# A change to a kernel

A Trainium2 kernel in Tile. Each change is traced through the code before it is run; then its result is given, and at the end why.

## The inputs

From the reference program:

~~~python
D_MODEL = 1024
BATCH = 1
SEQ = 1024
DEPTH = 2
RNN_WIDTH = 1024
RNN_BLOCKS = 16
RNN_CONV = 4
LRU_C = 8.0
NSA_HEADS = 16
NSA_KV_HEADS = 4
HEAD_DIM = 64
GQA_REP = NSA_HEADS // NSA_KV_HEADS
CMP_BLOCK = 32
CMP_STRIDE = 16
CMP_HIDDEN = 128
SLC_BLOCK = 64
SLC_TOPK = 4
WINDOW = 256
Q_CHUNK = 64
FORCE_BONUS = 1.0e4
ROPE_THETA = 500000.0
ROPE_DIM = HEAD_DIM // 4
SC_WIDTH = D_MODEL
SC_CONV = 3
D_FF = 2816
FFN_CONV = 3
EPS = 1e-6
NEG = -1e30
AB_SPLITS = (RNN_WIDTH, RNN_WIDTH, NSA_HEADS * HEAD_DIM) + (NSA_KV_HEADS * HEAD_DIM,) * 6 + (3 * NSA_HEADS,)
AB_IN = sum(AB_SPLITS)
AB_MIX = RNN_WIDTH + NSA_HEADS * HEAD_DIM
kernel_name = 'hybrid_rglru_nsa_shortconv_trunk'
~~~

The reference program's inputs, by name, type and shape:

~~~text
x: float32 [1, 1024, 1024]
c: float32 [1, 1024]
mod_w: float32 [2, 1024, 6144]
mod_b: float32 [2, 6144]
norm_mix_pre: float32 [2, 1024]
norm_mix_post: float32 [2, 1024]
norm_ffn_pre: float32 [2, 1024]
norm_ffn_post: float32 [2, 1024]
ab_w_in: float32 [1, 1024, 4656]
ab_conv_w: float32 [1, 4, 1024]
ab_conv_b: float32 [1, 1024]
lru_w_r: float32 [1, 16, 64, 64]
lru_b_r: float32 [1, 1024]
lru_w_i: float32 [1, 16, 64, 64]
lru_b_i: float32 [1, 1024]
lru_lam: float32 [1, 1024]
cmp_pe_k: float32 [1, 32, 64]
cmp_pe_v: float32 [1, 32, 64]
cmp_wk1: float32 [1, 2048, 128]
cmp_wk2: float32 [1, 128, 64]
cmp_wv1: float32 [1, 2048, 128]
cmp_wv2: float32 [1, 128, 64]
ab_w_out: float32 [1, 2048, 1024]
sc_w_in: float32 [1, 1024, 3072]
sc_conv_w: float32 [1, 3, 1024]
sc_conv_b: float32 [1, 1024]
sc_w_out: float32 [1, 1024, 1024]
ffn_w_gate: float32 [2, 1024, 2816]
ffn_w_up: float32 [2, 1024, 2816]
ffn_conv_w: float32 [2, 3, 2816]
ffn_conv_b: float32 [2, 2816]
ffn_w_down: float32 [2, 2816, 1024]
~~~

## The kernel

This version passes the check below. Parts that the changes do not touch are left out, as marked.

~~~python
import math
from contextlib import ExitStack
import itertools
import numpy as np
import concourse.bass as bass
import concourse.tile as tile
from concourse import mybir
from concourse._compat import with_exitstack
import concourse._compat as _compat
def _warn_once_fixed(msg, *args, **kwargs):
    kwargs.pop("level", None)
    pass
_compat.warn_once_per_call_stack = _warn_once_fixed
_compat.log.warn_once_per_call_stack = _warn_once_fixed
try:
    import concourse.bass as _b
    _b.log.warn_once_per_call_stack = _warn_once_fixed
except Exception:
    pass
FT = mybir.dt.float32
FR = mybir.dt.float32r
BF = mybir.dt.bfloat16
AF = mybir.ActivationFunctionType
OP = mybir.AluOpType
AX = mybir.AxisListType
PSUM = bass.MemoryType.PSUM
DRAM = bass.MemoryType.DRAM
T = 1024
D = 1024
NT = 8
NH = 16
NG = 4
HD = 64
FF = 2816
NF = FF // 128
NCMP = 64
NBLK = 16
NEG = -1e30
LRU_C = 8.0
EPS = 1e-6
def _col_layout():
    lay, off = {}, 0
    for name, n in (("c", 8), ("mod_b0", 48), ("mod_b1", 48),
                    ("mix_pre0", 8), ("mix_pre1", 8), ("mix_post0", 8), ("mix_post1", 8),
                    ("ffn_pre0", 8), ("ffn_pre1", 8), ("ffn_post0", 8), ("ffn_post1", 8),
                    ("ab_cw", 32), ("ab_cb", 8), ("b_r", 8), ("b_i", 8), ("lam", 8),
                    ("pe_k", 16), ("pe_v", 16), ("sc_cw", 24), ("sc_cb", 8),
                    ("ffn_cw0", 66), ("ffn_cw1", 66), ("ffn_cb0", 22), ("ffn_cb1", 22),
                    ("ident", 128), ("wk2", 128), ("wv2", 64),
                    ("tkc", 96), ("rst", 96), ("cmask", 512), ("win", 384)):
        lay[name] = (off, n)
        off += n
    return lay, off
COL, NCOL = _col_layout()
N_SMALL, N_MID = COL["wk2"][0], COL["win"][0]
def _unit_order():
    order = []
    def mod(i, *vs):
        return [("mod", i, v, k) for v in vs for k in range(8)]
    for k in range(8):
        order += [("modk", k, h) for h in range(2)]
        order += [("ab", j) for j, after in zip((24, 25, 36), (0, 1, 2)) if after == k]
    later = mod(0, 2, 4, 3)
    ab = [("ab", 28), ("ab", 29), ("k1", 0), ("k1", 1)]
    ab += [("ab", j) for j in (26, 27, 32)] + [("v1", 0), ("v1", 1)]
    ab += [("ab", j) for j in (33, 16, 17, 18, 19, 20, 21, 22, 23, 34, 35)]
    ab += [("ab", 0), ("ab", 8)]
    for j in range(7):
        ab += [("ab", j + 1), ("lru", j), ("ab", 9 + j)]
    ab += [("lru", 7), ("ab", 30), ("ab", 31)]
    for n, u in enumerate(ab):
        order.append(u)
        if u[0] == "ab" and later and n > 0:
            order.append(later.pop(0))
    order.extend(later)
    for g in range(4):
        order += [("abo", 2 * g), ("abo", 2 * g + 1), ("abo", 8 + 2 * g), ("abo", 9 + 2 * g)]
    def ffn(i, mods):
        for c in range(NF // 2 + 1):
            if c < NF // 2:
                for f in (2 * c, 2 * c + 1):
                    order.extend([("fg", i, f), ("fu", i, f)])
                    if mods and f > 1:
                        order.append(mods.pop(0))
            if c == NF // 2:
                order.extend(mods)
                order.extend(("fd", i, f) for f in range(NF - 4, NF))
            elif 0 < c < NF // 2 - 1:
                order.extend([("fd", i, 2 * c - 2), ("fd", i, 2 * c - 1)])
                if mods:
                    order.append(mods.pop(0))
    ffn(0, mod(0, 5) + mod(1, 1, 0))
    mods = mod(1, 2, 4, 3)
    for c in range(5):
        if c < 4:
            for j in (2 * c, 2 * c + 1):
                for k in (1, 2, 0):
                    order.append(("sc", 8 * k + j))
                    if mods:
                        order.append(mods.pop(0))
        if c in (1, 2):
            order.extend([("sco", 2 * c - 2), ("sco", 2 * c - 1)])
        if c == 4:
            order.extend(("sco", j) for j in range(4, 8))
    ffn(1, mod(1, 5))
    return order
UNITS = _unit_order()
GATES = ("ab", 36)
N_FIRST = 19
def _is_raw(u):
    return u[0] in ("mod", "modk", "lru")
def _is_mod(u):
    return u[0] == "mod"
class K:
    def __init__(self, ctx, tc, aps, stop_after=None, dbg=None):
        self.ctx, self.tc, self.nc = ctx, tc, tc.nc
        self.aps = aps
        self.stop_after = stop_after
        self.dbg = dbg or {}
    def pool(self, name, bufs=1, **kw):
        return self.tc.tile_pool(name=name, bufs=bufs, reuse_waits="tile", **kw)
    def col(self, name, j=0, n=1):
        o = COL[name][0] + j
        return self.colt[:, o:o + n]
    def pool_sub(self, out, a, b):
        self.nc.gpsimd.tensor_tensor(out, a, b, op=OP.subtract)
    def pool_add(self, out, a, b):
        self.nc.gpsimd.tensor_tensor(out, a, b, op=OP.add)
    def w_init(self, ns, nw):
        self.ns, self.nw = ns, nw
        self.w_next = 0
        self.w_st, self.w_hl = {}, {}
        self.w_dma_n, self.w_cap = 0, len(UNITS)
        self.w_done = set()
        self.w_split_n = 0
        self.w_used = set()
        self.mod_due = []
    def w_first(self, i):
        return i < N_FIRST and i % (self.n0 + self.ns) < self.n0
    def w_room(self):
        i = self.w_dma_n
        same = [k for k in range(i) if self.w_first(k) == self.w_first(i)]
        n = self.n0 if self.w_first(i) else self.ns
        return len(same) < n or same[-n] in self.w_done
    def w_pump(self, ahead):
        upto = min(len(UNITS), self.w_next + ahead)
        while True:
            moved = False
            while self.w_dma_n < min(len(UNITS), self.w_cap) and self.w_room():
                i = self.w_dma_n
                if self.w_first(i):
                    st = self.p_w0.tile([128, 1024], FT, name="w_st0", bufs=self.n0)
                else:
                    st = self.p_w.tile([128, 1024], FT, name="w_st", bufs=self.ns)
                n = 256 if UNITS[i][0] == "lru" else 1024
                self.nc.sync.dma_start(st[:, :n], self.aps["wu"][i][:, :n])
                self.w_st[i] = st
                self.w_dma_n += 1
                moved = True
            while self.w_split_n < upto and self.w_split_n < self.w_dma_n:
                i = self.w_split_n
                if _is_raw(UNITS[i]):
                    self.w_split_n += 1
                    moved = True
                    continue
                prev = [k for k in range(i) if not _is_raw(UNITS[k])]
                if len(prev) >= self.nw and prev[-self.nw] not in self.w_used:
                    break
                hi = self.p_w.tile([128, 1024], FR, name="w_hi", bufs=self.nw)
                lo = self.p_w.tile([128, 1024], FR, name="w_lo", bufs=self.nw)
                st = self.w_st.pop(i)
                if UNITS[i] == GATES:
                    h3, s3 = (x.rearrange("p (k n) -> p k n", n=128) for x in (hi, st))
                    self.nc.scalar.copy(h3[:, :, :64], s3[:, :, :64])
                    self.pool_sub(h3[:, :, 64:], s3[:, :, :64], h3[:, :, :64].bitcast(FT))
                    self.w_hl[i] = h3
                    self.w_done.add(i)
                    self.w_split_n += 1
                    moved = True
                    continue
                self.nc.scalar.copy(hi, st)
                for c in (slice(0, 512), slice(512, 1024)):
                    self.pool_sub(lo[:, c], st[:, c], hi[:, c].bitcast(FT))
                self.w_hl[i] = (hi.rearrange("p (k n) -> p k n", n=128), lo.rearrange("p (k n) -> p k n", n=128))
                self.w_done.add(i)
                self.w_split_n += 1
                moved = True
            if not moved:
                return
    def w_get(self, want, ahead=3):
        i = self.w_next
        assert UNITS[i] == want, (UNITS[i], want)
        self.w_pump(1)
        self.w_next += 1
        self.w_pump(ahead)
        if _is_raw(UNITS[i]):
            return i, self.w_st[i]
        assert i in self.w_hl, (i, want)
        return i, self.w_hl[i]
    def w_free(self, i, pump=0):
        if _is_raw(UNITS[i]):
            self.w_done.add(i)
            self.w_st.pop(i)
        else:
            self.w_hl.pop(i)
        self.w_used.add(i)
        if pump:
            self.w_pump(pump)
    def mod_unit(self, i, v, k):
        nc = self.nc
        ui, st = self.w_get(("mod", i, v, k))
        if k == 0:
            self.macc = self.new_macc(v)
            nc.vector.tensor_scalar(self.macc, st, self.cact[:, 0:1], None, op0=OP.mult)
        else:
            nc.vector.scalar_tensor_tensor(self.macc, st, self.cact[:, k:k + 1], self.macc, op0=OP.mult, op1=OP.add)
        self.w_free(ui)
        if k == 7:
            macc = self.macc
            def columns():
                m = self.psbig().rearrange("p a (b n) -> p (a b) n", n=128)
                for j in range(8):
                    nc.tensor.transpose(m[:, j, :], macc[:, j * 128:(j + 1) * 128], self.ident)
                mc = self.modc[:, i, v * 8:v * 8 + 8]
                nc.vector.tensor_reduce(mc, m, axis=AX.X, op=OP.add)
                nc.vector.tensor_tensor(mc, mc, self.col(f"mod_b{i}", v * 8, 8), op=OP.add)
            self.mod_due.append(columns)
    def mods_here(self, limit=99):
        n = 0
        while n < limit and self.w_next < len(UNITS) and _is_mod(UNITS[self.w_next]):
            self.mod_unit(*UNITS[self.w_next][1:])
            n += 1
            if n % 8 == 5 and self.mod_due:
                self.mod_due.pop()()
        if self.mod_due:
            self.mod_due.pop()()
    def mod_col(self, gain, i, v):
        c = self.p_sm.tile([128, 8], FT, name="rowc", bufs=2)
        self.nc.vector.scalar_tensor_tensor(c, self.modc[:, i, v * 8:v * 8 + 8], 1.0, self.col(gain, 0, 8), op0=OP.add, op1=OP.mult)
        return c
    def row(self, out, gain, i, v):
        nc = self.nc
        c = self.mod_col(gain, i, v)
        for h in range(2):
            ps = self.ps1()
            for k in range(4):
                nc.tensor.transpose(ps[:, k * 128:(k + 1) * 128], c[:, 4 * h + k:4 * h + k + 1].to_broadcast([128, 128]), self.ident)
            nc.scalar.copy(out[:, h * 512:(h + 1) * 512], ps)
    def rstd(self, x, junk):
        nc = self.nc
        v = self.p_sm.tile([128, 1], FT, name="rs_v", bufs=8)
        nc.scalar.activation(junk, x, AF.Square, accum_out=v)
        nc.vector.tensor_scalar(v, v, 1.0 / D, EPS, op0=OP.mult, op1=OP.add)
        r = self.p_sm.tile([128, 1], FT, name="rs_r", bufs=8)
        nc.gpsimd.tensor_tensor(r, v, self.mhalf, op=OP.pow)
        return r
    def bnd1(self, tt, rowG, src, dst, x, last=False):
        nc = self.nc
        s = slice(tt * 128, (tt + 1) * 128)
        nc.sync.dma_start(x, src[s, :])
        y = self.y[:, tt, :]
        r = self.rstd(y, self.junk())
        nc.vector.tensor_tensor(y, y, rowG, op=OP.mult)
        nc.vector.scalar_tensor_tensor(x, y, r, x, op0=OP.mult, op1=OP.add)
        nc.sync.dma_start(dst[s, :], x)
        if not last:
            r = self.rstd(x, self.junk())
            nc.scalar.activation(y, x, AF.Copy, scale=r)
        return r
    def hold(self, ws, r):
        t = self.p_sm.tile([128, 1], FT, name="hold", bufs=2)
        for hi, lo in ws:
            self.nc.gpsimd.tensor_tensor(t, hi[:, 0, 0:1].bitcast(FT), r, op=OP.mult)
    def to_h(self, src, half, A, B, tmp, ks=range(8)):
        nc = self.nc
        s = slice(half * 512, (half + 1) * 512)
        for k in ks:
            ps = self.ps1()
            for q in range(4):
                nc.tensor.transpose(ps[:, q * 128:(q + 1) * 128], src(4 * half + q)[:, k * 128:(k + 1) * 128], self.ident)
            hf = tmp()
            nc.vector.tensor_scalar(hf, ps, A[:, k:k + 1], B[:, k:k + 1], op0=OP.mult, op1=OP.add)
# ... lines 283 to 287 left out
    def proj(self, w, ps, m=128, halves=(0, 1)):
        hi, lo = w
        n = 0
        for k in range(8):
            for st, mv in ((hi, self.hh), (hi, self.hl), (lo, self.hh)):
                for h in halves:
                    self.nc.tensor.matmul(ps[:m, h, :], st[:, k, :m], mv[:, k, h * 512:(h + 1) * 512],
                                          start=(n == 0), stop=(n == 23))
                n += 1
    def down(self, tt, ws, acts, ps):
        n, last = 0, 3 * len(ws) - 1
        s = slice(tt * 128, (tt + 1) * 128)
        for (ah, al), (hi, lo) in zip(acts, ws):
            for st, mv in ((ah, hi), (ah, lo), (al, hi)):
                for h in range(2):
                    self.nc.tensor.matmul(ps[:, h, :], st[:, s], mv[:, 4 * h:4 * h + 4, :],
                                          start=(n == 0), stop=(n == last))
                n += 1
    def y_add(self, tt, ps):
        nc = self.nc
        y = self.y[:, tt, :]
        p = ps.rearrange("p a b -> p (a b)")
        if tt in self.y_has:
            nc.vector.tensor_tensor(y, p, y, op=OP.add)
        else:
            nc.scalar.copy(y, p)
            self.y_has.add(tt)
    def split(self, hi, lo, x, eng="pool", act=True):
        if act:
            self.nc.scalar.copy(hi, x)
        else:
            self.nc.vector.tensor_copy(hi, x)
        if eng == "pool":
            self.pool_sub(lo, x, hi.bitcast(FT))
        else:
            self.nc.vector.tensor_tensor(lo, x, hi.bitcast(FT), op=OP.subtract)
    def run(self):
        nc, tc, ctx, aps = self.nc, self.tc, self.ctx, self.aps
        self.p_c = ctx.enter_context(tc.tile_pool(name="const", bufs=1))
        self.p_sm = ctx.enter_context(tc.tile_pool(name="small", bufs=2))
        self.p_w = ctx.enter_context(tc.tile_pool(name="w", bufs=4))
        self.p_d = ctx.enter_context(tc.tile_pool(name="dram", bufs=1, space=DRAM))
        self.colt = self.p_c.tile([128, N_SMALL], FT, name="colt")
# ... lines 331 to 333 left out
        self.win = self.p_c.tile([128, 384], FT, name="win")
        o = COL["win"][0]
        nc.sync.dma_start(self.win, aps["cols"][:, o:o + 384])
        self.mhalf = self.p_c.tile([128, 1], FT, name="mhalf")
        nc.vector.memset(self.mhalf, -0.5)
        self.modc = self.p_c.tile([128, 2, 48], FT, name="modc")
        self.cact = self.p_c.tile([128, 8], FT, name="cact")
        nc.scalar.activation(self.cact, self.col("c", 0, 8), AF.Silu)
        self.w_init(3, 5)
        self.d_x = [self.p_d.tile([T, D], FT, name=f"d_x{i}") for i in range(3)]
        self.d_q = self.p_d.tile([NH, 2, HD, T], FT, name="d_q")
        self.d_k = self.p_d.tile([2, NG, 2, HD, T], FT, name="d_k")
        self.d_v = self.p_d.tile([2, NG, 128, NT * 2 * HD], FT, name="d_v")
        self.d_pg = self.p_d.tile([NG, NT, 128, 4, NCMP], FT, name="d_pg")
        self.d_rn = self.p_d.tile([8, 128, 2, T], FT, name="d_rn")
# ... lines 349 to 352 left out
        self.y = p_y.tile([128, NT, D], FT, name="y")
# ... lines 354 to 361 left out
    def mixer_ab_in(self, es, es_kv):
# ... lines 363 to 366 left out
        self.vcmp = p_ac.tile([128, NG, 2, HD], FR, name="vcmp")
        self.gates = p_ac.tile([128, NT, 48], FT, name="gates")
        self.sel = p_ac.tile([128, NG, NT, NBLK], FT, name="sel")
        self.psbig = lambda: p_ps.tile([128, 2, 512], FT, name="mm")
        self.ps1 = lambda: p_ps.tile([128, 2, 512], FT, name="mm")[:, 0, :]
        self.hh = p_h.tile([128, 8, T], FR, name="hh")
        self.hl = p_h.tile([128, 8, T], FR, name="hl")
        flat = lambda ps: ps.rearrange("p a b -> p (a b)")
        two = ("t1", "t2")
        mkbig = lambda p, two: lambda name, dt=FT: p.tile([128, 1024], dt, name=name, bufs=2 if name in two else 1)
        with self.pool("wkA0") as p:
            xs = []
            xt = p.tile([128, 8, T], FT, name="xt")
            self.new_macc = lambda v: self.p_sm.tile([128, D], FT, name="macc", bufs=1)
            self.p_w0, self.n0 = p, 4
            caps = (0,0,1,2,2,2,2,2)
            for tt in range(NT):
                xs.append(p.tile([128, D], FT, name="xs", bufs=5))
                nc.sync.dma_start(xs[tt], aps["x"][tt * 128:(tt + 1) * 128, :])
                self.w_cap = caps[tt]
                self.w_pump(0)
# ... lines 388 to 391 left out
            A = p.tile([128, 8], FT, name="A0")
# ... lines 393 to 395 left out
            def x_tile(tt):
                x = xs[tt]
                r = self.rstd(x, self.hl[:, tt, :])
                if tt < 5:
                    nc.gpsimd.tensor_scalar(x, x, r, 0.0, op0=OP.mult, op1=OP.add)
                else:
                    nc.vector.tensor_scalar(x, x, r, None, op0=OP.mult)
                psf = xps[tt % 3].rearrange("p a (b n) -> p (a b) n", n=128)
                for k in range(8):
                    nc.tensor.transpose(psf[:, k, :], x[:, k * 128:(k + 1) * 128], self.ident)
                nc.scalar.copy(xt[:, :, tt * 128:(tt + 1) * 128], psf)
            def mod_k(k, h, ui, w):
                st = w.rearrange("p (k n) -> p k n", n=256)
                if h == 0:
                    mas[k] = p.tile([128, 2, 2, 128], FT, name="ma", bufs=4)
# ... lines 411 to 430 left out
            def h_k(k):
                sc, sh = A[:, k:k + 1], self.modc[:, 0, k:k + 1]
                hf = p.tile([128, D], FT, name="xs", bufs=5)
                nc.scalar.activation(self.hh[:, k, :], xt[:, k, :], AF.Identity, scale=sc, bias=sh)
                nc.scalar.activation(hf, xt[:, k, :], AF.Identity, scale=sc, bias=sh)
                for s in (slice(0, 512), slice(512, 1024)):
                    self.pool_sub(self.hl[:, k, s], hf[:, s], self.hh[:, k, s].bitcast(FT))
                ks.append(k)
                for want in opened:
                    part(want, k)
            def part(want, k):
                w, ps = opened[want][1:]
                if want == GATES:
                    parts = ((w, self.hh, 128), (w, self.hl, 64))[::1 if k < 7 else -1]
                else:
                    parts = ((w[0], self.hh, 128), (w[1], self.hh, 128), (w[0], self.hl, 128))
                for n, (st, mv, m) in enumerate(parts):
                    for h in range(2):
                        nc.tensor.matmul(ps[:m, h, :], st[:, k, :m], mv[:, k, h * 512:(h + 1) * 512],
                                         start=(k == 0 and n == 0), stop=(k == 7 and n == len(parts) - 1))
            def next_unit():
                u = UNITS[self.w_next]
                ui, w = self.w_get(u, 1)
                if u[0] == "modk":
                    mod_k(u[1], u[2], ui, w)
                else:
                    opened[u] = (ui, w, self.psbig())
                    for k in ks:
                        part(u, k)
# ... lines 460 to 469 left out
        sp8 = p_ac.tile([128, 2, 8], FT, name="sp8")
        spt = p_ac.tile([128, 6, 8], FT, name="spt")
# ... lines 472 to 490 left out
        colt2 = p.tile([128, N_MID - N_SMALL], FT, name="colt2")
        nc.sync.dma_start(colt2, aps["cols"][:, N_SMALL:N_MID])
        def col2(name):
            o, n = COL[name]
            return colt2[:, o - N_SMALL:o - N_SMALL + n]
        due = []
        seq = itertools.count()
        def later(n, f):
            due.append((self.tick + n, next(seq), f))
        def run_due():
            now = sorted(d for d in due if d[0] <= self.tick)
            for d in now:
                due.remove(d)
            for d in now:
                d[2]()
        self.tick = 0
        def unit(want, m=128):
            ui, w = self.w_get(want)
            ps = self.psbig()
            self.proj(w, ps, m)
            self.w_free(ui)
            return ps
        def step():
            self.tick += 1
            run_due()
            self.mods_here()
        KCW = T + 16
        es_r = ExitStack()
        kcp = es_r.enter_context(self.pool("kc"))
        bdk = [p.tile([128, NG, 128], FR, name=f"bdk{b}") for b in range(2)]
        vcmp = self.vcmp
        z = p.tile([128, 128], FT, name="z")
# ... lines 523 to 526 left out
        for nm in ("wk2", "wv2"):
            n = COL[nm][1]
            hi, lo = p.tile([128, n], FR, name=nm + "h"), p.tile([128, n], FR, name=nm + "l")
# ... lines 530 to 532 left out
        def kc_unit(b, t):
            if t == 0:
                kcs[b] = []
                for e in range(2):
                    x = kcp.tile([128, NG, KCW], FR, name=f"kc{e}")
# ... lines 538 to 545 left out
            for s in range(2):
                for o in range(2):
                    src = flat(ps)[64 * s:64 * s + 64, o:]
                    r = slice(64 * o, 64 * o + 64)
                    g = 2 * t + s
                    nc.scalar.copy(hi[r, g, :T - o], src)
                    nc.vector.tensor_tensor(lo[r, g, :T - o], src, hi[r, g, :T - o].bitcast(FT), op=OP.subtract)
            step()
        def compress(b):
            kc = kcs[b]
            us = [self.w_get(("k1" if b == 0 else "v1", i)) for i in range(2)]
            ps = self.psbig()
            hid = ps[:, 0, 0:256]
            ba = p.tile([128, 128], FT, name="cba")
            nc.vector.memset(ba, 0.0)
            n = 0
            for lp in range(16):
                hi, lo = us[lp // 8][1]
                mv = [x[:, :, 2 * lp:2 * lp + 1009:16] for x in kc]
                for st, m in ((hi, mv[0]), (hi, mv[1]), (lo, mv[0])):
# ... lines 566 to 568 left out
            for lp in range(16):
                for st in us[lp // 8][1]:
                    nc.vector.scalar_tensor_tensor(ba, st[:, lp % 8, :].bitcast(FT), pe[:, lp:lp + 1], ba, op0=OP.mult, op1=OP.add)
            nc.tensor.transpose(ps[:, 1, 0:128], ba, self.ident)
            for u in us:
                self.w_free(u[0])
            bs = p.tile([128, 1], FT, name="cbias")
# ... lines 576 to 578 left out
            gh, gl_ = p.tile([128, 256], FR, name="cgh"), p.tile([128, 256], FR, name="cgl")
# ... lines 580 to 603 left out
        def k_unit(b, t):
            ps = unit(("ab", (28 if b == 0 else 32) + t))
            hi, lo = big("t1", FR), big("t2", FR)
            nc.scalar.copy(hi, flat(ps))
            nc.vector.tensor_tensor(lo, flat(ps), hi.bitcast(FT), op=OP.subtract)
            for e, x in enumerate((hi, lo)):
                for s in range(2):
                    nc.sync.dma_start(self.d_k[b, 2 * t + s, e], x[64 * s:64 * s + 64].bitcast(FT))
            step()
# ... lines 613 to 621 left out
        def gates_t():
            ps = self.psbig()
            for tt in range(NT):
                nc.tensor.transpose(ps[:, 0, tt * 64:(tt + 1) * 64], gl[:64, tt * 128:(tt + 1) * 128], self.ident[:64, :64])
            nc.scalar.copy(gates, ps[:, 0, :].rearrange("p (t c) -> p t c", c=64)[:, :, :48])
# ... lines 627 to 641 left out
        cs = rp.tile([128, 2, T], FT, name="cs")
        nc.sync.dma_start(cs, aps["rope"])
        def rope(rows, n):
            xs = []
            for x in range(2):
                a = rp.tile([128, T], FT, name=f"ra{x}")
                b = rp.tile([128, T], FT, name="ru")
                nc.sync.dma_start(a[:n], rows(x, 0))
                nc.sync.dma_start(b[:n], rows(x, 1))
                self.pool_add(a[:n], a[:n], b[:n])
                xs.append(a)
            c, s = cs[:n, 0], cs[:n, 1]
            for x in range(2):
                t = rp.tile([128, T], FT, name="rt")
                u = rp.tile([128, T], FT, name="ru")
                nc.vector.tensor_tensor(t[:n], xs[x][:n], c, op=OP.mult)
                nc.vector.tensor_tensor(u[:n], xs[1 - x][:n], s, op=OP.mult)
                nc.vector.tensor_tensor(t[:n], t[:n], u[:n], op=OP.subtract if x == 0 else OP.add)
                hi = rp.tile([128, T], FR, name="rh")
                lo = rp.tile([128, T], FR, name="rl")
# ... lines 662 to 668 left out
        def q_cmp(j, qh, ql):
# ... lines 670 to 678 left out
            def trans():
# ... lines 680 to 688 left out
                mx = p.tile([128, 16], FT, name="cmx")
# ... lines 690 to 693 left out
                sr = p.tile([128, 16], FT, name="csr")
# ... lines 695 to 698 left out
                if j % 2 == 0:
                    imps[g] = p.tile([128, NT, NCMP + 4], FT, name="imp")
# ... lines 701 to 706 left out
                nc.gpsimd.tensor_tensor(pg.rearrange("p (t s n) -> p t s n", t=NT, s=2), s4,
                                        g4[:, :, :, None].to_broadcast([128, NT, 2, NCMP]), op=OP.mult)
                dst = self.d_pg[g, :, :, 2 * (j % 2):2 * (j % 2) + 2, :].rearrange("t p s n -> p t (s n)")
                nc.sync.dma_start(dst, pg.rearrange("p (t n) -> p t n", t=NT))
                if j % 2 == 1:
                    topk(g)
            later(1, trans)
        def topk(g):
            im = imps[g]
            n = NT - 2
            s = p.tile([128, 5, n, NBLK], FT, name="tk")
            m8 = p.tile([128, n, 8], FT, name="tkm")
            c = p.tile([128, 2, n], FT, name="tkn")
# ... lines 720 to 747 left out
        def flush():
            while due:
                self.tick += 1
                run_due()
        later(2, lambda: rope(lambda x, e: self.d_q[:, e, 8 * x:8 * x + 8, :], 128))
        def v_unit(b, t, vt, mk_vx):
            ps = unit(("ab", (30 if b == 0 else 34) + t))
            nc.scalar.copy(vt, flat(ps))
            def v_t():
                ps = self.psbig()
                psf = ps.rearrange("p a (b n) -> p (a b) n", n=128)
                for tt in range(NT):
                    nc.tensor.transpose(psf[:, tt, :], vt[:, tt * 128:(tt + 1) * 128], self.ident)
                src = psf.rearrange("p t (g d) -> p g t d", g=2)
                for gg in range(2):
                    vx = mk_vx().rearrange("p (t e d) -> p t e d", t=NT, e=2)
                    nc.scalar.copy(vx[:, :, 0, :], src[:, gg])
                    nc.vector.tensor_tensor(vx[:, :, 1, :], src[:, gg], vx[:, :, 0, :].bitcast(FT), op=OP.subtract)
                    nc.sync.dma_start(self.d_v[b, 2 * t + gg], vx.rearrange("p t e d -> p (t e d)").bitcast(FT))
            later(2-b, v_t)
# ... lines 768 to 777 left out
        def conv(j):
            ps = unit(("ab", j))
            X = flat(ps)
            xc = big("t1")
            cw = lambda k: self.col("ab_cw", k * 8 + j)
            nc.scalar.activation(xc, X, AF.Identity, scale=cw(3), bias=self.col("ab_cb", j))
            for s in (1, 2, 3):
                nc.vector.scalar_tensor_tensor(xc[:, s:], X[:, :T - s], cw(3 - s), xc[:, s:], op0=OP.mult, op1=OP.add)
            xh, xl = big("t2", FR), big("t3", FR)
            self.split(xh, xl, xc)
            step()
            return xc, xh, xl
        def gate(j):
            ps = unit(("ab", 8 + j))
            gg = big("t4")
            nc.scalar.activation(gg, flat(ps), AF.Gelu_apprx_tanh)
            step()
            return gg
        def rnn(j, xc, xh, xl, gg):
            ui, bd = self.w_get(("lru", j))
            bh, bl = p.tile([128, 256], FR, name="bdh", bufs=1), p.tile([128, 256], FR, name="bdl", bufs=1)
# ... lines 799 to 826 left out
            nc.sync.dma_start(self.d_rn[j, :, 1, :], yl.bitcast(FT))
        nxt = conv(0), gate(0)
        for j in range(7):
            (x, gg), x1 = nxt, conv(j + 1)
            rnn(j, *x, gg)
            nxt = x1, gate(j + 1)
        rnn(7, *nxt[0], nxt[1])
        vxs = iter(("t4","t1","t1","t5"))
        v_unit(0, 0, big("t2"), lambda: big(next(vxs), FR))
# ... lines 836 to 839 left out
    def att_first(self):
        p = self.p_kv
        self.KV = {}
        self.load_k(0)
        self.order = [(g, qt) for g in range(NG) for qt in ((0, 4, 1, 5, 2, 6, 3, 7) if g < NG - 1 else (0, 4, 5, 1, 6, 2, 7, 3))]
        self.first = self.unit_load(*self.order[0])
    def load_k(self, g):
        ks = []
        for b in range(2):
            t = self.p_kv.tile([128, 2, T], FT, name=f"k{b}", bufs=2 if b == 0 else 1)
            for s in range(2):
                self.nc.sync.dma_start(t[64 * s:64 * s + 64], self.d_k[b, g].rearrange("e d t -> d e t"))
            ks.append(t.bitcast(FR))
        self.KV[g] = [ks, None]
    def load_v(self, g):
        vs = []
        for b in range(2):
            t = self.p_kv.tile([128, NT, 2, HD], FT, name=f"v{b}", bufs=1)
            self.nc.sync.dma_start(t.rearrange("p t e d -> p (t e d)"), self.d_v[b, g])
            vs.append(t.bitcast(FR))
        self.KV[g][1] = vs
    def unit_load(self, g, qt):
        nc, p = self.nc, self.p_kv
        nk = 128 * (qt + 1)
        q = p.tile([128, 4, 128], FT, name="q", bufs=2)
        nc.sync.dma_start(q, self.d_q[4 * g:4 * g + 4, :, :, qt * 128:(qt + 1) * 128].rearrange("h e d t -> (e d) h t"))
        pg = p.tile([128, 4, NCMP], FT, name="pg", bufs=2)
        nc.sync.dma_start(pg, self.d_pg[g, qt])
        return {"g": g, "qt": qt, "q": q.bitcast(FR), "pg": pg, "nk": nk}
    def attention(self, es):
# ... lines 870 to 876 left out
        self.junk = lambda: p2.tile([128, D], BF, name="junk")
        mk_pb = lambda: p2.tile([128, 1024], FT, name="pb", bufs=4)
        mk_ol = lambda: p2.tile([64, 4, 128], FT, name="ol", bufs=1)
        mk_of = lambda: p2.tile([128, 2, 128], FT, name="of", bufs=1)
        mk_oc = lambda: p2.tile([128, 2, 2, 128], FR, name="oc", bufs=2)
        for f in (mk_pb, self.junk, mk_ol, mk_of, mk_oc):
            f()
        p2.tile([128, 512], FT, name="dummy", bufs=1)
        self.ps1 = lambda: p_dn.tile([128, 512], FT, name="dn")
# ... lines 886 to 889 left out
        def y_half(tt, h, ps):
            y = self.y[:, tt, h * 512:(h + 1) * 512]
            if (tt, h) in self.y_has:
                nc.vector.tensor_tensor(y, ps, y, op=OP.add)
            else:
                nc.scalar.copy(y, ps)
                self.y_has.add((tt, h))
        def down_half(tt, h, ws, ah, al, s):
            ps = p_dn.tile([128, 512], FT, name="dn")
            n, last = 0, 3 * len(ws) - 1
            for f, (hi, lo) in enumerate(ws):
                for st, mv in ((ah, hi), (ah, lo), (al, hi)):
                    nc.tensor.matmul(ps, st[:, f, s], mv[:, 4 * h:4 * h + 4, :], start=(n == 0), stop=(n == last))
                    n += 1
            y_half(tt, h, ps)
        rn = {}
        def rn_load(c, tt):
            t = p.tile([128, 2, 2, 128], FT, name="rn", bufs=3)
            for f in range(2):
                nc.sync.dma_start(t[:, f], self.d_rn[2 * c + f, :, :, tt * 128:(tt + 1) * 128])
            rn[c, tt] = t.bitcast(FR)
        def filler(c, ws):
            tts = [qt for _, qt in self.order[8 * c:8 * c + 8]]
            rn_load(c, tts[0])
            for n, tt in enumerate(tts):
                if n < 7:
                    rn_load(c, tts[n + 1])
                t = rn.pop((c, tt))
                for h in range(2):
                    yield lambda h=h, t=t, tt=tt: down_half(tt, h, ws, t[:, :, 0, :], t[:, :, 1, :], slice(0, 128))
        def score_steps(st):
            g, qt, nk, q = (st[k] for k in ("g", "qt", "nk", "q"))
            bt = p.tile([128, T], FT, name="bt", bufs=1)
# ... lines 923 to 930 left out
            for hp in range(2):
                mx = p.tile([128, 2, 4], FT, name="mx", bufs=3)
                sm = p.tile([128, 2, 2], FT, name="sm", bufs=3)
                for hh in range(2):
                    h = 2 * hp + hh
                    P = mk_pb() if qt >= 4 else p.tile([128, 512], FT, name="ps", bufs=4)
                    W = p.tile([128, 384], FT, name="pw", bufs=8)
                    st["P"].append(P)
                    st["W"].append(W)
                    def scores(h=h, hh=hh, P=P, W=W, mx=mx, sm=sm):
                        prev = -3e38
                        for c0 in range(0, nk, 512):
                            n = min(512, nk - c0)
                            ps = p_s.tile([128, 512], FT, name="s")
# ... lines 945 to 950 left out
                        ps = p_s.tile([128, 512], FT, name="s")
# ... lines 952 to 962 left out
                def norm(hp=hp, sm=sm):
                    nc.vector.reciprocal(sm, sm)
                    nc.vector.tensor_tensor(sm, sm, gates[:, qt, 4 * g + 2 * hp:4 * g + 2 * hp + 2, 1:3], op=OP.mult)
                    for hh in range(2):
                        P, W = st["P"][2 * hp + hh], st["W"][2 * hp + hh]
                        nc.gpsimd.tensor_scalar(P[:, :nk], P[:, :nk], sm[:, hh, 0:1], 0.0, op0=OP.mult, op1=OP.add)
                        nc.gpsimd.tensor_scalar(W[:, :nw], W[:, :nw], sm[:, hh, 1:2], 0.0, op0=OP.mult, op1=OP.add)
                norm()
        def pv_steps(st):
# ... lines 972 to 976 left out
            O = p_o.tile([128, 4, 128], FT, name="o")
            last = len(items) - 1
            def tr(n):
                kind, k = items[n]
                ps = p_t.tile([128, 4, 128], FT, name="t")
                m = 64 if kind == "c" else 128
                for h in range(4):
                    if kind == "c":
                        src = pg[:, h, :]
                    elif kind == "s":
                        src = st["P"][h][:, k * 128:(k + 1) * 128]
                    else:
                        src = st["W"][h][:, k * 128 - w0:k * 128 - w0 + 128]
                    nc.tensor.transpose(ps[:m, h, :], src, self.ident)
                hi = p2.tile([128, 4, 128], FR, name="pth", bufs=3)
                nc.scalar.copy(hi[:m], ps[:m])
                if kind == "c":
                    nc.vector.tensor_tensor(hi[m:], ps[:m], hi[:m].bitcast(FT), op=OP.subtract)
                    tiles[n] = (hi, None)
                else:
                    lo = p2.tile([128, 4, 128], FR, name="ptl", bufs=3)
                    nc.vector.tensor_tensor(lo, ps, hi.bitcast(FT), op=OP.subtract)
                    tiles[n] = (hi, lo)
            def pv(n):
                kind, k = items[n]
                hi, lo = tiles.pop(n)
                if kind == "c":
                    v = self.vcmp[:, g]
                else:
                    v = vs[0 if kind == "s" else 1][:, k]
                if lo is not None:
                    nc.tensor.matmul(O[:64], v[:, 0, :], lo, start=False, stop=False)
                nc.tensor.matmul(O, v, hi, start=(n == 0), stop=(n == last))
            tr(0)
            yield
            for n in range(len(items)):
                if n + 1 < len(items):
                    tr(n + 1)
                pv(n)
                yield
            ol = mk_ol()
            nc.scalar.copy(ol, O[64:])
            of = mk_of()
            oc = mk_oc()
            for s in range(2):
                nc.vector.tensor_tensor(of[64 * s:64 * s + 64], O[:64, s:4:2, :], ol[:, s:4:2, :], op=OP.add)
            nc.scalar.copy(oc[:, 0], of)
            nc.vector.tensor_tensor(oc[:, 1], of, oc[:, 0].bitcast(FT), op=OP.subtract)
            st["oc"] = oc
            yield
        units = self.order
        wsr, wsa = {}, {}
        fill = {}
        def group_w(g):
            a = [self.w_get(("abo", 2 * g + i), 1) for i in range(2)]
            b = [self.w_get(("abo", 8 + 2 * g + i), 1) for i in range(2)]
            wsr[g], wsa[g] = a, b
            fill[g] = filler(g, [x[1] for x in a])
        cur = self.first
        for _ in score_steps_run(score_steps(cur)):
            pass
        for n, (g, qt) in enumerate(units):
            if n % 8 == 0:
                if n:
                    for x in wsr[g - 1] + wsa[g - 1]:
                        self.w_free(x[0])
                group_w(g)
            nxt = None
            sc = iter(())
            if n + 1 < len(units):
                if units[n + 1][0] != g:
                    load_k(g + 1)
                nxt = unit_load(*units[n + 1])
                sc = score_steps(nxt)
                if units[n + 1][0] != g:
                    load_v(g + 1)
            pvs = pv_steps(cur)
            npv = len(range(cur["qt"] + 1)) + 2 + min(3, cur["qt"] + 1) + 1
            ns, nf = 5, 2
            done_s = done_f = 0
            k = 0
            for _ in pvs:
                k += 1
                while done_s < ns and done_s * npv <= k * ns:
                    f = next(sc, None)
                    if f:
                        f()
                    done_s += 1
                while done_f < nf and (done_f + 1) * npv <= (k + 1) * nf:
                    f = next(fill[g], None)
                    if f:
                        f()
                    done_f += 1
            for f in sc:
                f()
            ws = [x[1] for x in wsa[g]]
            oc = cur["oc"]
            for h in range(2):
                down_half(qt, h, ws, oc[:, 0], oc[:, 1], slice(0, 128))
            if g == NG - 1:
                if n % 8 == 0:
                    rowG = self.p_sm.tile([128, D], FT, name="macc", bufs=1)
                    self.row(rowG, "mix_post0", 0, 2)
                    bx = self.p_kv.tile([128, 2, T], FT, name="k0", bufs=2)
                r = self.bnd1(qt, rowG, aps["x"], self.d_x[0], bx[:, n % 2, :])
            cur = nxt
        self.hold([u[1] for u in (wsr[NG - 1] + wsa[NG - 1])[1:]], r)
        for x in wsr[NG - 1] + wsa[NG - 1]:
            self.w_free(x[0])
    def rest(self, es):
        nc, tc, aps = self.nc, self.tc, self.aps
        p_ps = es.enter_context(self.pool("psF", 4, space=PSUM))
        p_h = es.enter_context(self.pool("hF"))
        p = es.enter_context(self.pool("wkF"))
        self.psbig = lambda: p_ps.tile([128, 2, 512], FT, name="mm")
        self.ps1 = lambda: p_ps.tile([128, 2, 512], FT, name="mm")[:, 0, :]
        self.hh = p_h.tile([128, 8, T], FR, name="hh")
        self.hl = p_h.tile([128, 8, T], FR, name="hl")
        flat = lambda ps: ps.rearrange("p a b -> p (a b)")
        big = lambda name, bufs=1, dt=FT: p.tile([128, 1024], dt, name=name, bufs=bufs)
        self.junk = lambda: p.tile([128, D], BF, name="junk")
        atile = lambda: (p.tile([128, 2, T], FR, name="ah", bufs=2), p.tile([128, 2, T], FR, name="al", bufs=2))
        def bnd2(i, gain, v_sc, v_sh, half, tmp, ks=range(8)):
            A, B = self.mod_col(gain, i, v_sc), self.modc[:, i, v_sh * 8:v_sh * 8 + 8]
            self.to_h(lambda tt: self.y[:, tt, :], half, A, B, tmp, ks)
        def chunk(kind, acts):
            us = [self.w_get(u) for u in kind]
            self.mods_here()
            for tt in range(NT):
                ps = self.psbig()
                self.down(tt, [u[1] for u in us], acts, ps)
                self.y_add(tt, ps)
            for u in us:
                self.w_free(u[0])
        pre = {}
        def pre_half(wants, half):
            for u in wants:
                self.mods_here()
                ui, w = self.w_get(u, 1)
                ps = self.psbig()
                self.proj(w, ps, halves=(half,))
                pre[u] = (ui, w, ps, 1 - half)
        def unit(want):
            if want in pre:
                ui, w, ps, half = pre.pop(want)
                self.proj(w, ps, halves=(half,))
            else:
                ui, w = self.w_get(want)
                ps = self.psbig()
                self.proj(w, ps)
            self.w_free(ui)
            return ps
        def last_chunk(kind, acts, i, gain, v, src, dst, nxt, wants=()):
            us = [self.w_get(u) for u in kind]
            rowG = self.p_sm.tile([128, D], FT, name="macc", bufs=1)
            self.row(rowG, gain, i, v)
            xs = [big("acc", 2), big("acc", 2), big("m", 2)]
            tm = big("m", 2)
            cnt = [0]
            def tmp():
                cnt[0] += 1
                return tm[:, 512 * (cnt[0] % 2):512 * (cnt[0] % 2) + 512]
            for tt in range(NT):
                ps = self.psbig()
                self.down(tt, [u[1] for u in us], acts, ps)
                self.y_add(tt, ps)
                self.bnd1(tt, rowG, src, dst, xs[tt % 3], nxt is None)
                if nxt and tt > 4:
                    bnd2(*nxt, 0, tmp, (range(0), range(0, 3), range(3, 8))[tt - 5])
            for u in us:
                self.w_free(u[0])
            if nxt:
                pre_half(wants, 0)
                bnd2(*nxt, 1, tmp)
        def gate_up(i, f):
            return unit(("fg", i, f)), unit(("fu", i, f))
        def gate_post(i, f, psg, psu, ah, al):
            X = flat(psg)
            acc = big("acc", 2)
            cw = lambda k: self.col(f"ffn_cw{i}", k * NF + f)
            nc.scalar.activation(acc, X, AF.Identity, scale=cw(2), bias=self.col(f"ffn_cb{i}", f))
            for s in (1, 2):
                nc.vector.scalar_tensor_tensor(acc[:, s:], X[:, :T - s], cw(2 - s), acc[:, s:], op0=OP.mult, op1=OP.add)
            nc.scalar.activation(acc, acc, AF.Silu)
            m = big("m", 2)
            nc.vector.tensor_tensor(m, acc, flat(psu), op=OP.mult)
            self.split(ah[:, f % 2], al[:, f % 2], m)
        def ffn(i, tail):
            self.y_has = set()
            acts = []
            for c in range(NF // 2):
                ah, al = atile()
                for e in range(2):
                    f = 2 * c + e
                    psg, psu = gate_up(i, f)
                    gate_post(i, f, psg, psu, ah, al)
                    acts.append((ah[:, e], al[:, e]))
                    self.mods_here()
                if 0 < c < NF // 2 - 1:
                    chunk([("fd", i, 2 * c - 2 + e) for e in range(2)], acts[:2])
                    acts = acts[2:]
            last_chunk([("fd", i, f) for f in range(NF - 4, NF)], acts, *tail)
        tmp = lambda: big("m", 2)[:, :512]
        bnd2(0, "ffn_pre0", 4, 3, 1, tmp)
        pre_half([("fg", 0, 0), ("fu", 0, 0)], 1)
        bnd2(0, "ffn_pre0", 4, 3, 0, tmp)
        ffn(0, (0, "ffn_post0", 5, self.d_x[0], self.d_x[1], (1, "mix_pre1", 1, 0), [("sc", 8), ("sc", 16)]))
        self.y_has = set()
        acts = []
        for c in range(4):
            ah, al = atile()
            for e in range(2):
                j = 2 * c + e
                pss = {}
                for k in (1, 2, 0):
                    pss[k] = unit(("sc", 8 * k + j))
                    if k == 2:
                        v, mv = big("acc", 2), big("m", 2)
                        nc.scalar.copy(v, flat(pss[2]))
                        nc.vector.tensor_tensor(mv, flat(pss[1]), v, op=OP.mult)
                        acc = big("acc", 2)
                        cw = lambda k: self.col("sc_cw", k * 8 + j)
                        nc.scalar.activation(acc, mv, AF.Identity, scale=cw(2), bias=self.col("sc_cb", j))
                        for s in (1, 2):
                            nc.vector.scalar_tensor_tensor(acc[:, s:], mv[:, :T - s], cw(2 - s), acc[:, s:], op0=OP.mult, op1=OP.add)
                    if k == 0:
                        m = big("m", 2)
                        nc.vector.tensor_tensor(m, acc, flat(pss[0]), op=OP.mult)
                        self.split(ah[:, e], al[:, e], m)
                    self.mods_here(1)
                acts.append((ah[:, e], al[:, e]))
            if c in (1, 2):
                chunk([("sco", 2 * c - 2 + e) for e in range(2)], acts[:2])
                acts = acts[2:]
        self.mods_here()
        last_chunk([("sco", j) for j in range(4, 8)], acts, 1, "mix_post1", 2, self.d_x[1], self.d_x[2], (1, "ffn_pre1", 4, 3),
                   [("fg", 1, 0), ("fu", 1, 0)])
        ffn(1, (1, "ffn_post1", 5, self.d_x[2], aps["out"], None))
def score_steps_run(it):
    for f in it:
        f()
        yield
@with_exitstack
def trunk_kernel(ctx, tc, aps, stop_after=None, dbg=None):
    K(ctx, tc, aps, stop_after, dbg).run()
def _cols_of(v):
    v = np.asarray(v, np.float32)
    return v.reshape(-1, 128).T
def host_arrays(inp):
    f = lambda k: np.asarray(inp[k], np.float32)
    cols = np.zeros((128, NCOL), np.float32)
    def put(name, a):
        o, n = COL[name]
        cols[:, o:o + n] = a
    put("c", _cols_of(f("c")[0]))
    for i in range(2):
        put(f"mod_b{i}", _cols_of(f("mod_b")[i]))
        for a, b in (("mix_pre", "norm_mix_pre"), ("mix_post", "norm_mix_post"),
                     ("ffn_pre", "norm_ffn_pre"), ("ffn_post", "norm_ffn_post")):
            put(f"{a}{i}", _cols_of(f(b)[i]))
        put(f"ffn_cw{i}", np.concatenate([_cols_of(f("ffn_conv_w")[i, k]) for k in range(3)], 1))
        put(f"ffn_cb{i}", _cols_of(f("ffn_conv_b")[i]))
    put("ab_cw", np.concatenate([_cols_of(f("ab_conv_w")[0, k]) for k in range(4)], 1))
    put("ab_cb", _cols_of(f("ab_conv_b")[0]))
    put("b_r", _cols_of(f("lru_b_r")[0]))
    put("b_i", _cols_of(f("lru_b_i")[0]))
    put("lam", _cols_of(f("lru_lam")[0]))
    put("pe_k", _cols_of(f("cmp_pe_k")[0]))
    put("pe_v", _cols_of(f("cmp_pe_v")[0]))
    put("sc_cw", np.concatenate([_cols_of(f("sc_conv_w")[0, k]) for k in range(3)], 1))
    put("sc_cb", _cols_of(f("sc_conv_b")[0]))
    put("wk2", np.concatenate([f("cmp_wk2")[0]] * 2, 1))
    put("wv2", f("cmp_wv2")[0])
    put("ident", np.eye(128, dtype=np.float32))
    q = np.arange(128)[:, None]
    k = np.arange(384)[None, :] - 256
    put("win", np.where((k <= q) & (k > q - 256), 0.0, NEG))
    t = (np.arange(NT)[None, :, None] * 128 + np.arange(128)[:, None, None])
    n = np.arange(NCMP)[None, None, :]
    put("cmask", np.where(16 * n + 31 <= t, 0.0, NEG).reshape(128, -1))
    b = np.arange(NBLK)[None, None, :]
    tkc = np.where((b == 0) | (b == t // 64), 1.0e4, 0.0) + np.where(b * 64 <= t, 0.0, NEG)
    put("tkc", tkc[:, 2:].reshape(128, -1))
    put("rst", np.broadcast_to(np.where(np.arange(96) % 16 == 0, 0.0, 1.0), (128, 96)))
    j = np.arange(128) % 8
    inv = np.power(np.float32(500000.0), -(j.astype(np.float32)) / np.float32(8)).astype(np.float32)
    ang = (np.arange(T, dtype=np.float32)[None, :] * inv[:, None]).astype(np.float32)
    rope = np.stack([np.cos(ang), np.sin(ang)], 1).astype(np.float32)
    wr, wi = f("lru_w_r")[0], f("lru_w_i")[0]
    lru = np.zeros((8, 128, 256), np.float32)
    for s in range(2):
        r = slice(64 * s, 64 * s + 64)
        lru[:, r, 64 * s:64 * s + 64] = wr[s::2]
        lru[:, r, 128 + 64 * s:192 + 64 * s] = wi[s::2]
    ab = f("ab_w_in")[0]
    ab = np.concatenate([ab, np.zeros((D, 4736 - ab.shape[1]), np.float32)], 1)
    srcs = {"ab": ab, "sc": f("sc_w_in")[0]}
    rows = {"abo": f("ab_w_out")[0], "sco": f("sc_w_out")[0]}
    mw, fg, fu, fd = f("mod_w"), f("ffn_w_gate"), f("ffn_w_up"), f("ffn_w_down")
    k1 = {"k1": f("cmp_wk1")[0], "v1": f("cmp_wv1")[0]}
    wu = np.empty((len(UNITS), 128, 1024), np.float32)
    ktile = lambda w, n: w[:, n * 128:(n + 1) * 128].reshape(8, 128, 128).transpose(1, 0, 2).reshape(128, 1024)
    for i, u in enumerate(UNITS):
        if u[0] == "lru":
            wu[i] = 0
            wu[i, :, :256] = lru[u[1]]
        elif u[0] in srcs:
            wu[i] = ktile(srcs[u[0]], u[1])
        elif u[0] in rows:
            wu[i] = rows[u[0]][u[1] * 128:(u[1] + 1) * 128]
        elif u[0] in k1:
            wu[i] = ktile(k1[u[0]][u[1] * 1024:(u[1] + 1) * 1024], 0)
        elif u[0] == "modk":
            w = mw[0][u[2] * 512:(u[2] + 1) * 512, :2048].reshape(4, 128, 2, 8, 128)[:, :, :, u[1]]
            wu[i] = w.transpose(1, 0, 2, 3).reshape(128, 1024)
        elif u[0] == "mod":
            wu[i] = mw[u[1]][u[3] * 128:(u[3] + 1) * 128, u[2] * 1024:(u[2] + 1) * 1024]
        elif u[0] == "fd":
            wu[i] = fd[u[1]][u[2] * 128:(u[2] + 1) * 128]
        else:
            wu[i] = ktile((fg if u[0] == "fg" else fu)[u[1]], u[2])
    return {"x": np.ascontiguousarray(f("x")[0]), "cols": cols, "rope": rope, "wu": wu}
def kernel(**inputs):
    import concourse.bacc as _bacc
    import concourse.tile as _tile
# ... lines 1302 to 1304 left out
    for name, a in host_arrays(inputs).items():
        arrays[f"in_{name}_dram"] = a
        aps[name] = nc.dram_tensor(f"in_{name}_dram", a.shape, mybir.dt.from_np(a.dtype), kind="ExternalInput").ap()
    aps["out"] = nc.dram_tensor("out_0_dram", (T, D), FT, kind="ExternalOutput").ap()
# ... lines 1309 to 1313 left out
~~~

## The check

Each version is built for the chip and then run in the instruction-level simulator with its race detector on. The run must end, and the outputs must be finite and agree with the reference within bounds. A version can fail by a data race, a semaphore race, a deadlock, NaN or inf, wrong values, a read of memory that it has not written, or a refusal by the build. The simulator fills memory that was never written with NaN and refuses most reads of bytes that still belong to an earlier tile. Tile gives a tile its slot at its first write; tiles of one tag take their slots in the order in which the code first writes them, while other ready work may be reordered; a deadlock over slots is found when the kernel is built.

## Change 1, to the kernel above

~~~diff
--- before.py
+++ after.py
@@ -96,7 +96,7 @@
             for j in (2 * c, 2 * c + 1):
                 for k in (1, 2, 0):
                     order.append(("sc", 8 * k + j))
-                    if mods:
+                    if mods and j > 0:
                         order.append(mods.pop(0))
         if c in (1, 2):
             order.extend([("sco", 2 * c - 2), ("sco", 2 * c - 1)])
@@ -1140,9 +1140,11 @@
                 ps = self.psbig()
                 self.down(tt, [u[1] for u in us], acts, ps)
                 self.y_add(tt, ps)
-                self.bnd1(tt, rowG, src, dst, xs[tt % 3], nxt is None)
+                r = self.bnd1(tt, rowG, src, dst, xs[tt % 3], nxt is None)
                 if nxt and tt > 4:
                     bnd2(*nxt, 0, tmp, (range(0), range(0, 3), range(3, 8))[tt - 5])
+            if nxt:
+                self.hold([u[1] for u in us[1:]], r)
             for u in us:
                 self.w_free(u[0])
             if nxt:
~~~

### Trace

1. Hunk 1 changes `if mods:` to `if mods and j > 0:` in the `sc` loop of `_unit_order`. It moves units of `mod(1, 2, 4, 3)` in `UNITS` and touches the tags `w_st`, `w_hi`, `w_lo`, `macc` and the columns of `modc`.
Hunk 2 keeps `r` from `bnd1` and, when `nxt` is set, calls `self.hold([u[1] for u in us[1:]], r)` before the `w_free` loop. It touches the tags `rs_r`, `hold` and `w_hi`, on GpSimd.

2. Where do the 24 mod units land? Before the change, 8 values of j times 3 values of k popped exactly 24. Now j = 0 pops none and j = 1..7 pop 21. The list holds v=2 k0..7, v=4 k0..7, v=3 k0..7.
- j=1 pops (2,0..2), j=2 pops (2,3..5), j=3 pops (2,6), (2,7), (4,0).
- j=4 pops (4,1..3), j=5 pops (4,4..6), j=6 pops (4,7), (3,0), (3,1).
- j=7 pops (3,2..4).

Units ("mod",1,3,5), (1,3,6) and (1,3,7) stay in `mods`.

3. Does any line add the remainder? At c == 4 the only line is `order.extend(("sco", j) for j in range(4, 8))`. The next call, `ffn(1, mod(1, 5))`, takes a fresh list, and its `order.extend(mods)` acts on that parameter. The three units are absent from `UNITS`.

4. Does the missing tail trip an assert? `mods_here` reads the unit from `UNITS[self.w_next]`, so it follows whichever mod unit stands there. At j = 0, `self.mods_here(1)` meets a non-mod unit and does nothing. In `pre_half`, ("sc",8) and ("sc",16) are now adjacent, and both `w_get` calls match. The `self.mods_here()` after the loop meets ("sco",4). `wu` is sized by `len(UNITS)`. Every `assert UNITS[i] == want` holds.

5. Who writes `modc[:, 1, 24:32]`? In the printed code it is `mc = self.modc[:, i, v * 8:v * 8 + 8]` inside `columns`, queued only under `if k == 7:`. For i=1, v=3 the unit k=7 never comes, so `columns` is never queued. The other writes of `modc` that could exist lie in `mod_k` and nearby lines, which are left out; its host data is `mw[0][..., :2048]`, layer 0, v = 0 and 1. No printed memset covers `modc`.

6. Who reads those bytes? The second `last_chunk` passes `nxt = (1, "ffn_pre1", 4, 3)`. In `bnd2`, `B = self.modc[:, i, v_sh * 8:v_sh * 8 + 8]` is `modc[:, 1, 24:32]`. At tt=5 `ks` is `range(0)`, so only `mod_col` with v=4 runs, and (4,7) was consumed at j=6. At tt=6, `to_h` issues `nc.vector.tensor_scalar(hf, ps, A[:, k:k + 1], B[:, k:k + 1], ...)` with k=0. That reads column 24 of layer 1 as a per-partition scalar. `modc` sits in the `const` pool opened first in `run`, so these bytes belonged to no earlier tile. The simulator holds NaN there, and `hf` becomes NaN.

7. Does the abandoned `macc` block a slot? The tag has `bufs=1`. The v=3 tile is written at k=0 and updated at k=1..4, with no later reader, so its release follows the k=4 update. `rowG` in `last_chunk` then takes the slot. The v=2 and v=4 `columns` run at the end of the `mods_here` call that consumed k=7, before the next k=0 write. No cycle forms here.

8. Is `hold` legal and ordered? `nc.gpsimd.tensor_tensor(t, hi[:, 0, 0:1].bitcast(FT), r, op=OP.mult)` has three [128, 1] fp32 operands in SBUF, none in PSUM. With `nxt` set, `last` is false and `r` is the second `rstd` result of tt=7, written by the GpSimd `pow` and tracked as a tile. `hi` was written by `nc.scalar.copy(hi, st)`. Three writes go to one `t`, which nothing reads.

9. Can `hold` deadlock the weight slots? `nw` = 5, with four held by `us` and one free. `r` depends on `down` at tt=7, which uses only the held four. The next split takes the fifth slot, the one after takes the slot of `us[0]`, which is not held, and later ones wait for `hold`. Nothing that `r` needs comes from those later units. The `w_st` slots (3) free after splits or after mod updates that precede them in code order, so the chain stays open.

10. The hold and slot questions closed at steps 7 to 9. The certain fault, on every schedule, is the read of `modc[:, 1, 24:32]` at tt=6 of the second `last_chunk`. The bytes are never written and never belonged to another tile, so the refusal for an earlier tile's bytes should not apply. The NaN fill should pass through `hf` into `hh` and `hl`, the layer-1 FFN, `y` and `out`. The forecast is a failure by NaN, with a report as an unwritten read the second possibility.

Verdict before the run: it produces NaN or inf (chance of passing: 2 in 100).

### Result

The version read memory that it had not written, or went out of bounds.

~~~text
RuntimeError: Attempt to read data for sbuf tensor modc_72 (id: 9) accessed memory that's uninitialized
~~~

## Trying a fix

Steps 2, 3, 5 and 6 found this fault. The message's `modc_72` is the tile `modc`; its uninitialized bytes are columns 24 to 31 of layer 1, missing with unit ("mod", 1, 3, 7). The repair appends all remaining `mods` before the last four `sco` units.

~~~diff
--- before.py
+++ after.py
@@ -102,4 +102,5 @@
             order.extend([("sco", 2 * c - 2), ("sco", 2 * c - 1)])
         if c == 4:
+            order.extend(mods)
             order.extend(("sco", j) for j in range(4, 8))
     ffn(1, mod(1, 5))
~~~

The bare `self.mods_here()` before the second `last_chunk` consumes the three appended units and runs `columns`, so `modc` is written before `bnd2` reads it. No tag is added, and `macc` is done before `rowG`. Three raw units in a row fit the three `w_st` slots, since each is freed before the next get. The remaining risk is a fault in `hold` or its schedule that the early stop hid; the completed build makes it small. Chance of passing: 92 in 100.

The patched version passed the check.

The run confirms that appending the three remaining units removes the unwritten read; no chip ran the patched version. It cures the fault and keeps j = 0 free of mod units and `hold` in place. It gives up the interleaving of those three units with `sc` units. Popping two units at three of the later pops would not mend it alone: after each `sc` unit `self.mods_here(1)` consumes one mod unit, so with a second one left in front the next `w_get` of an `sc` unit would fail its assert. Its limit would have to be raised as well (not run). The pass covers `hold` only together with the new order.

## Why change 1 failed

The deciding rule comes from the code: `columns` is the only printed writer of a `modc` slice for v = 3, and it is queued only under `if k == 7:`. A list of mod units must therefore reach `UNITS` whole. Before the change the `sc` loop made 8 × 3 = 24 pops for 24 units, and that count alone protected the read in `bnd2`.

A chip would be harmed too, since the shift before the layer-1 FFN would be whatever those SBUF bytes held (not run).

The trace in hindsight. The forecast of a failure and its cause were right; the manner was not. Steps 2, 3, 5 and 6 decided it.

Step 6 is false in "`hf` becomes NaN": the simulator refused the read as uninitialized. Step 10 is false in "The NaN fill should pass through": the run stopped at the read, the outcome it ranked second. That ranking was a guess about the checker.

Step 5 leaned on the left-out `mod_k`; the message confirms an unwritten part of `modc`. The patched version keeps `hold` and passes, which supports steps 8 and 9 in the simulator, under the patched order of units.

To carry over. When a change alters how often `mod` units are popped into `UNITS`, recount pops against the list length and find who reads the `modc` columns that the dropped k == 7 unit would have written. Here the simulator refused that read of unwritten SBUF at once, before any NaN spread.
